# A change to a kernel

A Trainium2 kernel in Tile. Each change is traced through the code before it is run; then its result is given, and at the end why.

## The inputs

From the reference program:

~~~python
D_MODEL = 1024
BATCH = 1
SEQ = 1024
DEPTH = 2
MIX_WIDTH = D_MODEL
M_HEADS = 4
M_HEAD_DIM = (MIX_WIDTH // 2) // M_HEADS
M_WIDTH = M_HEADS * M_HEAD_DIM
A_HEADS = 8
A_HEAD_DIM = (MIX_WIDTH - M_WIDTH) // A_HEADS
A_WIDTH = A_HEADS * A_HEAD_DIM
D_FF = 4 * D_MODEL
CONV_WIDTH = 5
M_CHUNK = 64
DILATED_PATTERNS = ((128, 1), (512, 4), (2048, 16))
BAND_BLOCK = 64
ROPE_THETA = 10000.0
NORM_EPS = 1e-6
NEG_INF = -1e30
IN_SPLITS = (M_WIDTH, M_WIDTH, M_WIDTH, M_WIDTH, 2 * M_HEADS, 2 * M_HEADS, A_WIDTH, A_WIDTH, A_WIDTH)
IN_WIDTH = 4 * M_WIDTH + 4 * M_HEADS + 3 * A_WIDTH
kernel_name = "hybrid_mlstm_dilated_attn_encoder"
_drawn_inputs = setup_inputs
def setup_inputs(seed: int = 0) -> dict:
    key = jax.random.key(seed)
    ks = jax.random.split(key, 13)
    f32 = jnp.float32
    nrm = lambda k, shape: jax.random.normal(k, shape, f32)
    x = nrm(ks[0], (BATCH, SEQ, D_MODEL))
    norm1_g = 1.0 + 0.02 * nrm(ks[1], (DEPTH, D_MODEL))
    w_in = nrm(ks[2], (DEPTH, D_MODEL, IN_WIDTH)) * D_MODEL ** -0.5
    conv_w = nrm(ks[3], (DEPTH, CONV_WIDTH, 2 * M_WIDTH)) * CONV_WIDTH ** -0.5
    gate_i_b = 0.1 * nrm(ks[4], (DEPTH, 2 * M_HEADS))
    gate_f_b = (jnp.tile(jnp.linspace(3.0, 6.0, M_HEADS, dtype=f32), 2)[None, :]
                + 0.1 * nrm(ks[5], (DEPTH, 2 * M_HEADS)))
    head_norm_g = 1.0 + 0.02 * nrm(ks[6], (DEPTH, M_WIDTH))
    w_out = nrm(ks[7], (DEPTH, MIX_WIDTH, D_MODEL)) * MIX_WIDTH ** -0.5
    norm2_g = 1.0 + 0.02 * nrm(ks[8], (DEPTH, D_MODEL))
    w_up = nrm(ks[9], (DEPTH, D_MODEL, D_FF)) * D_MODEL ** -0.5
    w_down = nrm(ks[10], (DEPTH, D_FF, D_MODEL)) * D_FF ** -0.5
    final_g = 1.0 + 0.02 * nrm(ks[11], (D_MODEL,))
    return {"x": x, "norm1_g": norm1_g, "w_in": w_in, "conv_w": conv_w,
            "gate_i_b": gate_i_b, "gate_f_b": gate_f_b, "head_norm_g": head_norm_g,
            "w_out": w_out, "norm2_g": norm2_g, "w_up": w_up, "w_down": w_down,
            "final_g": final_g}
def setup_inputs(seed=0):
    import zlib
    import numpy as np
    out = dict(_drawn_inputs(seed))
    spreads = {}
    factors = {'norm1_g': 3.377,
     'gate_i_b': 25.262,
     'head_norm_g': 5.574,
     'final_g': 8.077,
     'norm2_g': 3.002}
    for name, (base, spread) in spreads.items():
        noise = np.random.default_rng([zlib.crc32(name.encode()), seed]).standard_normal(out[name].shape)
        drawn = base * np.exp(spread * noise) if base else spread * noise
        out[name] = __import__('jax').numpy.asarray(drawn.astype(out[name].dtype))
    for name, factor in factors.items():
        out[name] = (out[name] * factor).astype(out[name].dtype)
    return out
~~~

## The kernel

This version passes the check below. Parts that the changes do not touch are left out, as marked.

~~~python
import math
import numpy as np
import concourse.bacc as bacc
import concourse.bass as bass
import concourse.tile as tile
from concourse import mybir
from concourse.bass_utils import run_bass_kernel_spmd
from concourse.masks import make_identity
F32 = mybir.dt.float32
F32R = mybir.dt.float32r
AF = mybir.ActivationFunctionType
ALU = mybir.AluOpType
AX = mybir.AxisListType
PSUM = bass.MemoryType.PSUM
P = 128
D = 1024
S = 1024
KD = D // P
HALF = 512
DEPTH = 2
MH = 4
AH = 8
FF = 4096
NFF = FF // P
FCH = 8
NCH = NFF // FCH
NC = S // P
EPS = 1e-6
NEG = -1e30
KSCALE = 1.0 / math.sqrt(128.0)
def bc(ap, shape):
    return ap.to_broadcast(shape)
class Trunk:
    def __init__(self, tc, a, out):
        self.tc = tc
        self.nc = tc.nc
        self.a = a
        self.out = out
    def order(self, pool, tags):
        for tag, w, bufs in tags:
            pool.tile([P, w], F32, name=f"{tag}_", tag=tag, bufs=bufs)
    def tables(self, after):
        with self.tc.issue_after(after.ins):
            self.nc.scalar.preload_act_table_set("natural_log_exp_and_others")
    def ya(self, name, shape=(P, S), dt=F32):
        pool, tag = self.pools[self.L % 2]
        return pool.tile(list(shape), dt, name=name, tag=tag, bufs=KD)
    def yb(self, name, shape=(P, S), dt=F32):
        pool, tag = self.pools[1 - self.L % 2]
        return pool.tile(list(shape), dt, name=name, tag=tag, bufs=KD)
    def wload(self, src):
        raw = self.wp.tile([P, 4, P], F32, name="wr", tag="wr", bufs=3)
        self.nc.sync.dma_start(raw, src)
        return self.wsplit(raw)
    def wsplit(self, raw):
        nc = self.nc
        with self.tc.high_priority(400):
            wh = self.wp.tile([P, 4, P], F32R, name="wh", tag="wh", bufs=3)
            nc.scalar.copy(wh, raw)
            wl = self.wp.tile([P, 4, P], F32R, name="wl", tag="wl", bufs=3)
            nc.gpsimd.tensor_tensor(out=wl, in0=raw, in1=wh.bitcast(F32), op=ALU.subtract)
        return wh, wl
    def mm3(self, ps, w, j, xhl, t, start, stop):
        wh, wl = w
        xh, xl = xhl
        sl = slice(t * HALF, (t + 1) * HALF)
        nc = self.nc
        nc.tensor.matmul(ps, wh[:, j, :], xh[:, sl], start=start, stop=False)
        nc.tensor.matmul(ps, wh[:, j, :], xl[:, sl], start=False, stop=False)
        nc.tensor.matmul(ps, wl[:, j, :], xh[:, sl], start=False, stop=stop)
    def pj2(self):
        return [self.pj.tile([P, HALF], F32, name="pj", tag="pj", bufs=3) for _ in range(2)]
    def sumsq(self, acc, x, t, first):
        nc = self.nc
        sl = slice(t * HALF, (t + 1) * HALF)
        if first:
            nc.scalar.activation(acc[:, sl], x, AF.Square)
        else:
            sq = self.nrm.tile([P, HALF], F32, name="sq", tag="sq", bufs=2)
            nc.scalar.activation(sq, x, AF.Square)
            (nc.gpsimd, nc.vector)[t].tensor_tensor(out=acc[:, sl], in0=acc[:, sl], in1=sq, op=ALU.add)
    def rsqrt(self, r, v, tmp):
        nc = self.nc
        nc.scalar.activation(r, v, AF.Ln)
        nc.scalar.activation(r, r, AF.Exp, scale=-0.5)
        nc.vector.scalar_tensor_tensor(out=tmp, in0=r, scalar=-0.5, in1=r, op0=ALU.mult, op1=ALU.mult)
        nc.vector.tensor_tensor(out=tmp, in0=tmp, in1=v, op=ALU.mult)
        nc.vector.scalar_tensor_tensor(out=r, in0=tmp, scalar=1.5, in1=r, op0=ALU.add, op1=ALU.mult)
    def rms_half(self, r, acc, t):
        nc = self.nc
        sl = slice(t * HALF, (t + 1) * HALF)
        ps = self.pj.tile([P, HALF], F32, name="pj", tag="pj", bufs=3)
        nc.tensor.matmul(ps, self.ones, acc[:, sl], start=True, stop=True)
        v = self.nrm.tile([P, HALF], F32, name="sq", tag="sq", bufs=2)
        nc.scalar.activation(v, ps, AF.Identity, scale=1.0 / D, bias=self.eps)
        tmp = self.nrm.tile([P, HALF], F32, name="sq", tag="sq", bufs=2)
        self.rsqrt(r[:, sl], v, tmp)
    def rms(self, acc):
        nc = self.nc
        r = self.nrm.tile([P, S], F32, name="r", tag="r", bufs=2)
        for t in range(2):
            self.rms_half(r, acc, t)
        return r
    def norm(self, xT, g, order, cuts):
        nc = self.nc
        acc = self.nrm.tile([P, S], F32, name="acc", tag="r", bufs=2)
        hs = [None] * KD
        for d in order:
            hi = self.hlp.tile([P, S], F32R, name="hh", tag="hh", bufs=KD)
            lo = self.yb("hl", dt=F32R)
            for a, b in zip(cuts, cuts[1:]):
                nc.scalar.activation(hi[:, a:b], xT[d][:, a:b], AF.Copy, scale=g[:, d:d + 1])
                nc.vector.scalar_tensor_tensor(out=lo[:, a:b], in0=xT[d][:, a:b], scalar=g[:, d:d + 1],
                                               in1=hi[:, a:b].bitcast(F32), op0=ALU.mult, op1=ALU.subtract)
            for t in range(2):
                self.sumsq(acc, xT[d][:, t * HALF:(t + 1) * HALF], t, d == order[0])
            hs[d] = hi, lo
        return hs, acc
    def evac_r(self, out, ps, r, t):
        with self.tc.high_priority(400):
            self.nc.vector.tensor_tensor(out=out, in0=ps, in1=r[:, t * HALF:(t + 1) * HALF], op=ALU.mult)
    def proj(self, L, n, hs):
        ps = self.pj2()
        for i in range(2):
            w = self.wload(self.a["w_in"][L, n, :, 4 * i:4 * i + 4])
            for t in range(2):
                for j in range(4):
                    k = 4 * i + j
                    self.mm3(ps[t], w, j, hs[k], t, k == 0, k == KD - 1)
        return ps
    def gates(self, L, hs, acc, pl, order):
        nc = self.nc
        n_ = [0]
        def T():
            n_[0] += 1
            tag, bufs = (("G", 7),)[0]
            return pl.tile([P, S], F32, name=f"g{n_[0]}", tag=tag, bufs=bufs)
        ps = [self.mx.tile([P, HALF], F32, name="ps", tag="s", bufs=2) for _ in range(2)]
        ws = self.ws0 or [self.wload(self.a["w_in"][L, 0, :, 4 * i:4 * i + 4]) for i in range(2)]
        for k in order:
            for t in range(2):
                self.mm3(ps[t], ws[k // 4], k % 4, hs[k], t, k == order[0], k == order[-1])
        self.ws0 = None
        ws = [self.wload(self.a["w_in"][L, 1, :, 4 * i:4 * i + 4]) for i in range(2)]
        self.ahead = self.pj2()
        for t in range(2):
            if t == 1:
                r = self.rms(acc)
            for k in range(KD):
                self.mm3(self.ahead[t], ws[k // 4], k % 4, hs[k], t, k == 0, k == KD - 1)
        rsF, rsB, ngF, ngB = [self.ya("rs") for _ in range(4)]
        for t_, base, col, val in ((rsF, 1.0, 0, 0.0), (rsB, 1.0, P - 1, 0.0),
                                   (ngF, 0.0, 0, NEG), (ngB, 0.0, P - 1, NEG)):
            nc.gpsimd.memset(t_, base)
# ... lines 155 to 179 left out
        MF, MB = y, u
# ... lines 181 to 183 left out
        MT = self.ya("MT")
        nc.scalar.activation(MB, MB, AF.Copy, scale=mB)
        nc.vector.scalar_tensor_tensor(out=MT, in0=MF, scalar=mF, in1=MB, op0=ALU.mult, op1=ALU.add)
        def tiny(w=NC):
            n_[0] += 1
            return pl.tile([P, w], F32, name=f"t{n_[0]}", tag=f"t{n_[0]}")
# ... lines 190 to 215 left out
        nat = self.gnat.tile([P, 3, NC, 8], F32, name="nat", tag="nat", bufs=1)
        for i, src in enumerate((e, w, fl)):
            pt = self.mx.tile([P, NC, 32], F32, name="pt", tag="s", bufs=2)
# ... lines 219 to 222 left out
    def m_proj(self, L, h, hs, r, mp):
        nc = self.nc
        base = 1 + 4 * h
        so = mp.tile([P, S], F32, name="so", tag=f"so{h % 2}", bufs=1)
        ps, self.ahead = self.ahead or self.proj(L, base, hs), None
        for t in range(2):
            self.evac_r(so[:, t * HALF:(t + 1) * HALF], ps[t], r, t)
        qk = []
        for i in range(2):
            ps = self.proj(L, base + 1 + i, hs)
            z = mp.tile([P, S + 4], F32, name="z", tag="z", bufs=3)
# ... lines 234 to 237 left out
            c = mp.tile([P, S], F32, name="c", tag="qk", bufs=4)
# ... lines 239 to 244 left out
        last = None
        for c, eng in zip(qk[::-1], (nc.vector, nc.gpsimd)):
            sg = mp.tile([P, S + 4], F32, name="sg", tag="z", bufs=3)
            if last is None:
                last = nc.scalar.activation(sg[:, 0:S], c, AF.Sigmoid)
            else:
                with self.tc.issue_after(last.ins):
                    last = nc.scalar.activation(sg[:, 0:S], c, AF.Sigmoid)
            eng.tensor_tensor(out=c, in0=c, in1=sg[:, 0:S], op=ALU.mult)
        with self.tc.issue_after(last.ins):
            last = nc.scalar.activation(so, so, AF.Sigmoid)
        self.tables(last)
        ps = self.proj(L, base + 3, hs)
        zv = mp.tile([P, S + 4], F32, name="zv", tag="z", bufs=3)
        for t in range(2):
            self.evac_r(zv[:, t * HALF:(t + 1) * HALF], ps[t], r, t)
        v1 = mp.tile([P, NC, P + 1], F32, name="v1", tag=f"v1{h % 2}", bufs=1)
        nc.gpsimd.memset(v1[:, :, P:P + 1], 1.0)
        for g in range(2):
            pt = self.mx.tile([P, 4, P], F32, name="pt", tag="s", bufs=2)
            for c in range(4):
                nc.tensor.transpose(pt[:, c], zv[:, (4 * g + c) * P:(4 * g + c + 1) * P], self.ident)
            nc.scalar.copy(v1[:, 4 * g:4 * g + 4, 0:P], pt)
        return qk[0], qk[1], so, v1
    def m_head(self, L, h, prj, gt, mp):
        nc = self.nc
        q, k, so, v1 = prj
        MT, inter, nat = gt
        G = lambda nm, shape: mp.tile(shape, F32, name=nm, tag="G", bufs=7)
        E, qi, dec = [], [], []
        for d in range(2):
            row = d * MH + h
            e = G("E", [P, NC, P])
            nc.vector.stream_shuffle(out=e.rearrange("p c t -> p (c t)"), in_=MT, mask=[row] * 32)
            nc.gpsimd.tensor_tensor(out=e, in0=e, in1=self.cm[:, d:d + 1].to_broadcast([P, NC, P]), op=ALU.add)
            nc.vector.tensor_tensor(out=e, in0=nat[:, 0, :, row:row + 1].to_broadcast([P, NC, P]), in1=e,
                                    op=ALU.subtract)
            nc.scalar.activation(e, e, AF.Exp)
            E.append(e)
            x = G("qi", [P, S])
            nc.vector.stream_shuffle(out=x, in_=inter, mask=[row] * 32)
            dc = mp.tile([P, NC], F32, name="dec", tag="dec", bufs=4)
            nc.vector.tensor_copy(dc, x[:, (P - 1 if d == 0 else 0)::P])
            qi.append(x)
            dec.append(dc)
        for d in range(2):
            nc.vector.scalar_tensor_tensor(out=qi[d], in0=q, scalar=KSCALE, in1=qi[d], op0=ALU.mult, op1=ALU.mult)
        kn = G("kn", [P, NC, P])
        for g in range(2):
            pt = self.mx.tile([P, 4, P], F32, name="pt", tag="s", bufs=2)
            for c in range(4):
                nc.tensor.transpose(pt[:, c], k[:, (4 * g + c) * P:(4 * g + c + 1) * P], self.ident)
            nc.scalar.copy(kn[:, 4 * g:4 * g + 4], pt)
        for g in range(2):
            pt = self.mx.tile([P, 4, P], F32, name="pt", tag="s", bufs=2)
            for c in range(4):
                sl = slice((4 * g + c) * P, (4 * g + c + 1) * P)
                nc.tensor.matmul(pt[:, c], k[:, sl], q[:, sl], start=True, stop=True)
            for d in range(2):
                nc.vector.scalar_tensor_tensor(out=E[d][:, 4 * g:4 * g + 4], in0=pt, scalar=KSCALE,
                                               in1=E[d][:, 4 * g:4 * g + 4], op0=ALU.mult, op1=ALU.mult)
        H = [G("H", [P, NC, P + 2])[:, :, 0:P + 1] for d in range(2)]
        C = [None, None]
        pn = [None, None]
        for i in range(NC):
            for d in range(2):
                row = d * MH + h
                c = i if d == 0 else NC - 1 - i
                if i % 3 == 0:
                    pn[d] = self.mx.tile([P, 3, P + 1], F32, name="pn", tag="o", bufs=2)
                ps = pn[d][:, i % 3]
                nc.tensor.matmul(ps, E[d][:, c], v1[:, c], start=True, stop=i == 0)
                if i > 0:
                    nc.tensor.matmul(ps, qi[d][:, c * P:(c + 1) * P], C[d], start=False, stop=True)
                if i % 3 == 2 or i == NC - 1:
                    n = i % 3 + 1
                    dst = H[d][:, c - n + 1:c + 1] if d == 0 else H[d][:, c:c + n][:, ::-1]
                    nc.scalar.copy(dst, pn[d][:, :n])
                if i < NC - 1:
                    wv = mp.tile([P, P + 1], F32, name="wv", tag="wv", bufs=3)
                    nc.scalar.activation(wv, v1[:, c], AF.Copy, scale=nat[:, 1, c, row:row + 1])
                    pk = self.mx.tile([P, P + 1], F32, name="pk", tag="t", bufs=1)
                    nc.tensor.matmul(pk, kn[:, c], wv, start=True, stop=True)
                    Cn = mp.tile([P, P + 1], F32, name="C", tag=f"C{d}", bufs=2)
                    if i == 0:
                        nc.vector.tensor_copy(Cn, pk)
                    else:
                        nc.vector.scalar_tensor_tensor(out=Cn, in0=C[d], scalar=dec[d][:, c:c + 1],
                                                       in1=pk, op0=ALU.mult, op1=ALU.add)
                    C[d] = Cn
        return H
    def m_tail(self, L, h, prj, gt, H, mp):
        nc = self.nc
        so, nat = prj[2], gt[2]
        for d in range(2):
            row = d * MH + h
            den = mp.tile([P, NC], F32, name="den", tag="den", bufs=2)
            nc.vector.scalar_tensor_tensor(out=den, in0=H[d][:, :, P], scalar=-1.0, in1=H[d][:, :, P],
                                           op0=ALU.mult, op1=ALU.max)
            nc.vector.tensor_tensor(out=den, in0=den, in1=nat[:, 2, :, row], op=ALU.max)
            nc.vector.reciprocal(den, den)
            (nc.vector, nc.gpsimd)[d].tensor_tensor(out=H[d][:, :, 0:P], in0=H[d][:, :, 0:P],
                                                    in1=den.unsqueeze(2).to_broadcast([P, NC, P]), op=ALU.mult)
        hsum = H[0][:, :, 0:P]
        nc.vector.tensor_tensor(out=hsum, in0=hsum, in1=H[1][:, :, 0:P], op=ALU.add)
        sq = H[1][:, :, 0:P]
        nc.scalar.activation(sq, hsum, AF.Square)
        v, rr, tmp = [mp.tile([P, NC], F32, name=f"v{i}", tag=f"v{i}", bufs=2) for i in range(3)]
        nc.vector.tensor_reduce(out=v, in_=sq, axis=AX.X, op=ALU.add)
        nc.vector.tensor_scalar(out=v, in0=v, scalar1=1.0 / P, scalar2=EPS, op0=ALU.mult, op1=ALU.add)
        self.rsqrt(rr, v, tmp)
        nc.vector.tensor_tensor(out=hsum, in0=hsum, in1=rr.unsqueeze(2).to_broadcast([P, NC, P]), op=ALU.mult)
        y = self.ytile(h)
        for g in range(2):
            pt = self.mx.tile([P, 4, P], F32, name="pt", tag="s", bufs=2)
            for c in range(4):
                nc.tensor.transpose(pt[:, c], hsum[:, 4 * g + c], self.ident)
            sl = slice(g * HALF, (g + 1) * HALF)
            nc.vector.scalar_tensor_tensor(out=y[g], in0=pt.rearrange("p c t -> p (c t)"),
                                           scalar=self.hg[:, L, h:h + 1], in1=so[:, sl],
                                           op0=ALU.mult, op1=ALU.mult)
    def ytile(self, k):
        if k % 2 == 0:
            for t in range(2):
                self.Y[k // 4][t].append(self.ya("y", (P, 2, HALF)))
        return [self.Y[k // 4][t][k % 4 // 2][:, k % 2] for t in range(2)]
    def rope(self, ps, tabs, dst, ap):
        nc = self.nc
        swap = [(i + 16) % 32 for i in range(32)]
        for t in range(2):
            sl = slice(t * HALF, (t + 1) * HALF)
            c = ap.tile([P, HALF], F32, name="rc", tag="rp", bufs=3)
            s = ap.tile([P, HALF], F32, name="rs", tag="rp", bufs=3)
            with self.tc.high_priority(400):
                nc.vector.tensor_tensor(out=c, in0=ps[t], in1=tabs[0][:, sl], op=ALU.mult)
                nc.vector.stream_shuffle(out=s, in_=ps[t], mask=swap)
            nc.gpsimd.tensor_tensor(out=s, in0=s, in1=tabs[1][:, sl], op=ALU.mult)
            o, view = dst(t)
            nc.vector.tensor_tensor(out=o, in0=view(c), in1=view(s), op=ALU.add)
    def a_kq(self, L, p, hs, tabs, ap):
        nc = self.nc
        base = 1 + 4 * MH + 3 * p
        W = S + P
        kk = ap.tile([P, W], F32, name="kk", tag=f"kk{p % 2}", bufs=1)
        nc.gpsimd.memset(kk[:, 0:64], 0.0)
        nc.gpsimd.memset(kk[:, S + 64:W], 0.0)
        ps = self.proj(L, base, hs)
        same = lambda x: x
        self.rope(ps, tabs, lambda t: (kk[:, 64 + t * HALF:64 + (t + 1) * HALF], same), ap)
        qq = ap.tile([P, S], F32, name="qq", tag=f"qq{p % 2}", bufs=1)
        ps = self.proj(L, base + 1, hs)
        q4 = qq.rearrange("p (T r i) -> p T i r", T=NC, r=4)
        nat = lambda x: x.rearrange("p (T i r) -> p T i r", T=4, r=4)
        self.rope(ps, tabs, lambda t: (q4[:, 4 * t:4 * t + 4], nat), ap)
        return qq, kk
    def a_v(self, L, p, hs, r, ap):
        nc = self.nc
        W = S + P
        vt = ap.tile([P, W], F32, name="vt", tag="vt", bufs=1)
        nc.gpsimd.memset(vt[:, 0:64], 0.0)
        nc.gpsimd.memset(vt[:, S + 64:W], 0.0)
        ps = self.proj(L, 3 + 4 * MH + 3 * p, hs)
        for t in range(2):
            self.evac_r(vt[:, 64 + t * HALF:64 + (t + 1) * HALF], ps[t], r, t)
        v1 = ap.tile([P, NC + 1, P], F32, name="v1", tag="v1", bufs=1)
        v23 = ap.tile([P, 8, P], F32, name="v23", tag="v23", bufs=1)
        jobs = [(v1, i, vt[:, i * P:(i + 1) * P]) for i in range(NC + 1)]
        jobs += [(v23, 2 * rr + jt, vt[:, 64 + 512 * jt + rr:64 + 512 * (jt + 1):4]) for rr in range(4) for jt in range(2)]
        for lo, n in ((0, 4), (4, 4), (8, 1), (9, 4), (13, 4)):
            pt = self.mx.tile([P, 4, P], F32, name="pt", tag="t", bufs=2)
            for i in range(n):
                nc.tensor.transpose(pt[:, i], jobs[lo + i][2], self.ident)
            dst, j = jobs[lo][0], jobs[lo][1]
            nc.scalar.copy(dst[:, j:j + n], pt[:, :n])
        return v1, v23
    def a_pair(self, p, qk, v, ap):
        nc = self.nc
        (qq, kk), (v1, v23) = qk, v
        y = self.ytile(MH + p)
        p23 = [ap.tile([P, 2, 4, NC, 32], F32, name=f"p23{h}", tag=f"p23{h}", bufs=1) for h in range(2)]
        late = None
        def take1(T, o1, p1s):
            for b in range(2):
                for g in range(4):
                    gp = slice(32 * g, 32 * g + 32)
                    nc.tensor.matmul(o1[gp, T % 4], v1[:, T + b, gp], p1s[g // 2][:, b], start=b == 0, stop=b == 1)
            if T % 4 == 3:
                yv = y[T // 4].rearrange("p (T i r) -> p T r i", T=4, r=4)
                ov = o1.rearrange("p T (r i) -> p T r i", r=4)
                for i in range(4):
                    nc.scalar.copy(yv[:, i], ov[:, i])
        for T in range(NC):
            pss = [self.mx.tile([P, 2, 256], F32, name="ps", tag="s", bufs=2) for _ in range(2)]
            for h in range(2):
                hp = slice(64 * h, 64 * h + 64)
                nc.tensor.matmul(pss[h][:, 1], qq[hp, T * P:(T + 1) * P], kk[hp, T * P:T * P + 256],
                                 start=True, stop=True)
            for h in range(2):
                hp = slice(64 * h, 64 * h + 64)
                for r in range(4):
                    nc.tensor.matmul(pss[h][32 * r:32 * r + 32, 0], qq[hp, T * P + 32 * r:T * P + 32 * r + 32],
                                     kk[hp, 64 + r:64 + S:4], start=True, stop=True)
            if late:
                take1(*late)
            if T % 4 == 0:
                o1 = self.mx.tile([P, 4, P], F32, name="o1", tag="o", bufs=1)
            p1s = []
            for h in range(2):
                sm = ap.tile([P, 2, 256], F32, name="sm", tag="sm", bufs=3)
                nm, l = [ap.tile([P, 1], F32, name=n_, tag=n_, bufs=4) for n_ in ("nm", "l")]
                b0 = 32 * (NC - 1 - T)
                a0 = 480 + 256 * (2 if T == 0 else 0 if T == NC - 1 else 1)
                mk = self.am[:, b0:b0 + 2 * (a0 - b0)].rearrange("p (g w) -> p g w", g=2)[:, :, 0:256]
                nc.vector.tensor_tensor_reduce(out=sm, in0=pss[h], in1=mk, op0=ALU.add, op1=ALU.min, scale=-0.125,
                                               scalar=3e38, accum_out=nm)
                nc.scalar.activation(sm, sm, AF.Exp, scale=-1.0, bias=nm, accum_out=l)
                nc.vector.reciprocal(l, l)
                nc.vector.tensor_scalar(out=sm, in0=sm, scalar1=l, scalar2=None, op0=ALU.mult)
                pt = self.mx.tile([P, 4, P], F32, name="pt", tag="t", bufs=2)
                smf = sm.rearrange("p g w -> p (g w)")
                for i in range(4):
                    nc.tensor.transpose(pt[:, i], smf[:, i * P:(i + 1) * P], self.ident)
                p1 = ap.tile([P, 2, P], F32, name="p1", tag="p1", bufs=4)
                nc.scalar.copy(p1, pt[:, 2:4])
                nc.vector.tensor_copy(p23[h][:, :, :, T], pt[:, 0:2].rearrange("p j (r i) -> p j r i", r=4))
                p1s.append(p1)
            late = T, o1, p1s
        take1(*late)
        for g in range(2):
            o2 = self.mx.tile([P, 2, 256], F32, name="o2", tag="o", bufs=1)
            for rr in range(2):
                r = 2 * g + rr
                for jt in range(2):
                    for g4 in range(4):
                        gp = slice(32 * g4, 32 * g4 + 32)
                        nc.tensor.matmul(o2[gp, rr], v23[:, 2 * r + jt, gp],
                                         p23[g4 // 2][:, jt, r].rearrange("p T i -> p (T i)"),
                                         start=jt == 0, stop=jt == 1)
            for t in range(2):
                yg = y[t].rearrange("p (j r) -> p r j", r=4)[:, 2 * g:2 * g + 2]
                nc.vector.tensor_tensor(out=yg, in0=o2[:, :, t * P:(t + 1) * P], in1=yg, op=ALU.add)
    def layer(self, L, xT):
        tc, nc, a = self.tc, self.nc, self.a
        self.L = L
        order = (0, 1, 2, 3, 4, 5, 6, 7) if L == 0 else (1, 3, 5, 7, 0, 2, 4, 6)
        hs, acc = self.norm(xT, self.g1[:, L], order, (0, S) if L == 0 else (0, HALF, S))
        if L > 0:
            for d in range(KD):
                nc.gpsimd.dma_start(self.xd[:, d], xT[d])
        self.Y = [[[], []], [[], []]]
        with tc.tile_pool(name=f"mx{L}", bufs=1, space=PSUM, reuse_waits="tile") as self.mx:
            with tc.tile_pool(name=f"mp{L}", bufs=1, reuse_waits="tile") as mp:
                self.order(mp, (("z", S + 4, 3), ("so0", S, 1), ("v10", S + NC, 1), ("so1", S, 1),
                                ("v11", S + NC, 1), ("qk", S, 4), ("G", S + 2 * NC, 7)))
                r, gt = self.gates(L, hs, acc, mp, order)
                pend = None
                for h in range(MH):
                    prj = self.m_proj(L, h, hs, r, mp)
                    if pend is not None:
                        self.m_tail(*pend)
                    if h == MH - 1:
                        tabs = [self.ya("tab") for _ in range(2)]
                        for i in range(2):
                            nc.gpsimd.dma_start(tabs[i], a["rope"][:, i])
                            nc.gpsimd.tensor_tensor(out=tabs[i], in0=tabs[i], in1=r, op=ALU.mult)
                    pend = (L, h, prj, gt, self.m_head(L, h, prj, gt, mp), mp)
                self.m_tail(*pend)
        with tc.tile_pool(name=f"ax{L}", bufs=1, space=PSUM, reuse_waits="tile") as self.mx:
            with tc.tile_pool(name=f"ap{L}", bufs=1, reuse_waits="tile") as ap:
                self.order(ap, (("rp", HALF, 3), ("kk0", S + P, 1), ("qq0", S, 1), ("vt", S + P, 1)))
                self.am = ap.tile([P, 1792], F32, name="am", tag="am")
                nc.gpsimd.dma_start(self.am, a["am"])
                qk = self.a_kq(L, 0, hs, tabs, ap)
                for p in range(AH // 2):
                    v = self.a_v(L, p, hs, r, ap)
                    nxt = self.a_kq(L, p + 1, hs, tabs, ap) if p + 1 < AH // 2 else None
                    self.a_pair(p, qk, v, ap)
                    qk = nxt
        with tc.tile_pool(name=f"up{L}", bufs=1, reuse_waits="tile") as self.up:
            self.order(self.up, (("u2", HALF, 4), ("wb", HALF, 4)))
            x2 = [self.yb("x2") for _ in range(KD)]
            for o in range(KD):
                nc.gpsimd.dma_start(x2[o], (a["x"] if L == 0 else self.xd)[:, o])
            early = self.out_early(L, x2)
            with tc.tile_pool(name=f"dn{L}", bufs=1, space=PSUM, reuse_waits="tile") as self.dn:
                acc, op = self.out_proj(early)
                for c in range(NCH):
                    u, op = self.up_proj(L, c, acc, op)
                    op = self.down_proj(L, c, x2, u, op)
        return x2
    def parts(self, src):
        nc = self.nc
        hi, lo = [self.hlp.tile([P, 2, HALF], F32R, name="b", tag="hh", bufs=KD) for _ in range(2)]
        nc.scalar.copy(hi, src)
        nc.vector.tensor_tensor(out=lo, in0=src, in1=hi.bitcast(F32), op=ALU.subtract)
        return hi, lo
    def operand(self, b):
        return [self.parts(x) for x in b]
    def tsum(self, T, a, b, op):
        for j in range(2):
            self.nc.vector.tensor_tensor(out=T[j], in0=a[j], in1=b[j], op=op)
        return self.operand(T)
    def fetch(self, tag, src, m, h):
        if tag == "wa":
            w = [self.wp.tile([P, 4, P], F32, name="wr", tag="wr", bufs=3) for _ in range(3)]
            w.append(self.up.tile([P, 4, P], F32, name="wa", tag="wa"))
        else:
            w = [self.up.tile([P, 4, P], F32, name=tag, tag=tag, bufs=4) for _ in range(4)]
        for q in range(4):
            self.nc.sync.dma_start(w[q], src(q, m, h))
        return w
    def wsum(self, w, out, a, b, op):
        for q in range(4):
            (self.nc.gpsimd, self.nc.vector)[q % 2].tensor_tensor(out=w[out][q], in0=w[a][q], in1=w[b][q], op=op)
    def products(self, ws, parts):
        nc = self.nc
        res = []
        for w in ws:
            self.turn = (self.turn + 1) % 8
            if self.turn < 3 or self.dn is None:
                ps = self.pj.tile([P, HALF], F32, name="pj", tag="pj", bufs=3)
            else:
                ps = self.dn.tile([P, HALF], F32, name="ph", tag="ph", bufs=5)
            wh, wl = self.wsplit(w)
            for k in range(4):
                hi, lo = [x[:, k % 2] for x in parts[k // 2]]
                nc.tensor.matmul(ps, wh[:, k, :], hi, start=k == 0, stop=False)
                nc.tensor.matmul(ps, wh[:, k, :], lo, start=False, stop=False)
                nc.tensor.matmul(ps, wl[:, k, :], hi, start=False, stop=k == 3)
            res.append(ps)
        return res
    def add(self, out, a, b):
        self.nc.vector.tensor_tensor(out=out, in0=a, in1=b, op=ALU.add)
    def seven(self, src, B, op, take, nxt, early=None):
# ... lines 579 to 583 left out
        else:
            w[1, 0] = self.fetch(near, src, 1, 0)
            T = [self.up.tile([P, 2, HALF], F32, name="T", tag="T", bufs=2) for _ in range(2)]
        w[1, 1] = self.fetch(far, src, 1, 1)
        (B11, B12), (B21, B22) = B
        if not early:
            ps = self.products(w[0, 0], op)
        self.wsum(w, (1, 0), (0, 0), (1, 0), ALU.subtract)
        op = self.tsum(T, B22, B12, ALU.subtract)
        if not early:
            take(1, ps)
        ps = self.products(w[1, 0], op)
# ... lines 596 to 598 left out
        ps = self.products(w[1, 0], op)
        op = self.tsum(T, B21, T, ALU.subtract)
        if not early:
            self.wsum(w, (0, 0), (1, 0), (0, 0), ALU.add)
        take(6, ps)
        ps = self.products(w[1, 1], op)
        w[0, 1] = self.fetch(far, src, 0, 1)
        if not early:
            op = self.tsum(T, B12, B11, ALU.subtract)
            take(4, ps)
            ps = self.products(w[0, 0], op)
        op = self.operand(B21)
        take(4 if early else 5, ps)
        ps = self.products(w[0, 1], op)
        self.wsum(w, (1, 0), (0, 1), (1, 0), ALU.subtract)
        op = self.operand(B22)
        take(2, ps)
        ps = self.products(w[1, 0], op)
        op = nxt()
        take(3, ps)
        return op
    def into(self, x2, fin, early=False):
        u2 = [self.up.tile([P, HALF], F32, name="u2", tag="u2", bufs=4) for _ in range(4)]
        u3 = []
        X = lambda m, t, q: x2[2 * q + m][:, t * HALF:(t + 1) * HALF]
        ends = {4: (1, 0), 2: (0, 0), 3: (0, 1), 6 if early else 5: (1, 1)}
        def take(n, ps):
            if n == 7:
                u3.extend(self.up.tile([P, HALF], F32, name="u3", tag="u3", bufs=4) for _ in range(4))
            for q in range(4):
# ... lines 629 to 632 left out
                if n in (6, 7):
                    self.add(u3[q], ps[q], (u2 if n == 7 else u3)[q])
                if n == 6:
                    self.add(u2[q], ps[q], u2[q])
# ... lines 637 to 650 left out
    def out_early(self, L, x2):
# ... lines 652 to 654 left out
        T = [self.nrm.tile([P, 2, HALF], F32, name="T", tag="r", bufs=2) for _ in range(2)]
        acc, seen = [], [0, 0]
        def fin(o, t):
            if not acc:
                acc.append(self.nrm.tile([P, S], F32, name="acc", tag="r", bufs=2))
                self.B = [[[self.ya("B", (P, 2, HALF)) for _ in range(2)] for _ in range(2)] for _ in range(2)]
            x = x2[o][:, t * HALF:(t + 1) * HALF]
            nc.scalar.activation(self.B[o // 4][t][o % 4 // 2][:, o % 2], x, AF.Copy, scale=self.g2[:, L, o:o + 1])
            self.sumsq(acc[0], x, t, seen[t] == 0)
            seen[t] += 1
        take = self.into(x2, fin, True)
        (B11, B12), _ = self.Y
        op = self.operand(B11)
        ps = []
        for q in range(4):
            w = self.wp.tile([P, 4, P], F32, name="wr", tag="wr", bufs=3)
# ... lines 671 to 675 left out
        ps = []
        for q in range(4):
            w = self.wp.tile([P, 4, P], F32, name="wr", tag="wr", bufs=3)
# ... lines 679 to 683 left out
    def out_proj(self, early):
        src, take, rest, acc = early
        op = self.seven(src, self.Y, None, take, lambda: None, rest)
        return acc[0], self.operand(self.B[0][0])
    def up_proj(self, L, c, acc, op):
        nc = self.nc
        u = [[[self.up.tile([P, 2, HALF], F32, name="u", tag="u", bufs=8) for _ in range(2)] for _ in range(2)]
             for _ in range(2)]
        C = lambda m, t, q: u[m][t][q // 2][:, q % 2]
        def out(m, t):
            for x in u[m][t]:
                r = self.r2[:, t * HALF:(t + 1) * HALF].unsqueeze(1).to_broadcast([P, 2, HALF])
                nc.vector.scalar_tensor_tensor(out=x, in0=x, scalar=0.0, in1=r, op0=ALU.max, op1=ALU.mult)
                nc.scalar.activation(x, x, AF.Square)
# ... lines 698 to 719 left out
    def down_proj(self, L, c, x2, u, op):
        last = c + 1 == NCH
        take = self.into(x2, self.final(x2) if last and L == DEPTH - 1 else None)
        return self.seven(lambda q, m, h: self.a["w_down"][L, 2 * c + h, 2 * q + m], u, op, take,
                          lambda: None if last else self.operand(self.B[0][0]))
    def final(self, x2):
        nc = self.nc
        acc, r = [self.nrm.tile([P, S], F32, name=n, tag="r", bufs=2) for n in ("acc", "r")]
        seen = [0, 0]
        def fin(o, t):
            sl = slice(t * HALF, (t + 1) * HALF)
            x = x2[o][:, sl]
            self.sumsq(acc, x, t, seen[t] == 0)
            nc.scalar.activation(x, x, AF.Copy, scale=self.gf[:, o:o + 1])
            seen[t] += 1
            if seen[t] == KD:
                self.rms_half(r, acc, t)
                for o in range(KD):
                    x = x2[o][:, sl]
                    (nc.gpsimd if o % 3 == 2 else nc.vector).tensor_tensor(out=x, in0=x, in1=r[:, sl], op=ALU.mult)
                    nc.sync.dma_start(self.out[:, o, sl], x)
        return fin
    def run(self):
        tc, nc, a = self.tc, self.nc, self.a
        nc.scalar.preload_act_table_set("natural_log_exp_and_others")
        with tc.tile_pool(name="cst", bufs=1) as cp, tc.tile_pool(name="wp", bufs=1) as self.wp, \
                tc.tile_pool(name="hl", bufs=1) as self.hlp, tc.tile_pool(name="yx", bufs=1) as yxp, \
                tc.tile_pool(name="nrm", bufs=1) as self.nrm, tc.tile_pool(name="gnat", bufs=1) as self.gnat, \
                tc.tile_pool(name="pj", bufs=1, space=PSUM) as self.pj:
            self.L, self.pools = 0, ((yxp, "yx"), (self.hlp, "hl"))
            def const(nm, shape):
                t = cp.tile(shape, F32, name=nm, tag=nm)
                nc.gpsimd.dma_start(t, a[nm])
                return t
# ... lines 754 to 766 left out
            self.ident = cp.tile([P, P], F32, name="ident", tag="ident")
            make_identity(nc, self.ident)
            self.ones = cp.tile([P, P], F32, name="ones", tag="ones")
            nc.vector.memset(self.ones, 1.0)
            self.eps = cp.tile([P, 1], F32, name="eps", tag="eps")
# ... lines 772 to 782 left out
    rope = np.stack([np.cos(ang), np.sin(ang) * sgn[:, None]], 1).astype(np.float32)
# ... lines 784 to 796 left out
def w_in_columns():
    mq, mk, mv, mo, mi, mf = 0, 512, 1024, 1536, 2048, 2056
    aq, ak, av = 2064, 2576, 3088
    c = np.arange(P)
    cols = [mi + c % 16]
    for h in range(MH):
        cols += [b + h * P + c for b in (mo, mq, mk, mv)]
    quad, row = c // 32, c % 32
    rot = (quad // 2) * 64 + (row // 16) * 32 + (quad % 2) * 16 + row % 16
    for p in range(AH // 2):
        cols += [ak + p * P + rot, aq + p * P + rot, av + p * P + c]
    return cols
# ... lines 809 to 811 left out
    w_in = f["w_in"][:, :, cat(w_in_columns())]
# ... lines 813 to 828 left out
def kernel(**inputs):
    arrays = arrange(inputs)
    nc = bacc.Bacc("TRN2", target_bir_lowering=False, num_devices=1)
    a = {k: nc.dram_tensor(k, v.shape, mybir.dt.from_np(v.dtype), kind="ExternalInput").ap()
         for k, v in arrays.items()}
    out = nc.dram_tensor("out", (P, KD, S), F32, kind="ExternalOutput").ap()
    with tile.TileContext(nc) as tc:
        Trunk(tc, a, out).run()
    res = run_bass_kernel_spmd(nc, [arrays], core_ids=[0])
    o = np.asarray(res.results[0]["out"])
    return np.ascontiguousarray(o.transpose(1, 0, 2).reshape(D, S).T)[None]
~~~

## The check

Each version is built for the chip and then run in the instruction-level simulator with its race detector on. The run must end, and the outputs must be finite and agree with the reference within bounds. A version can fail by a data race, a semaphore race, a deadlock, NaN or inf, wrong values, a read of memory that it has not written, or a refusal by the build. The simulator fills memory that was never written with NaN and refuses most reads of bytes that still belong to an earlier tile. Tile gives a tile its slot at its first write; tiles of one tag take their slots in the order in which the code first writes them, while other ready work may be reordered; a deadlock over slots is found when the kernel is built. The race detector takes semaphore waits and drains, with what follows from them, as order. Queue order serves between TensorE's matmuls and transposes, except in the row-tile case below; on another engine it does not order a compute instruction's write after an earlier compute instruction's read, whatever the distance. It also counts as data races, when nothing orders them, two engines on one PSUM bank and 32-partition quadrant, reads included; two matmuls from different row tiles of one tiling mode into one bank and quadrant; and two Pool instructions in which different Q7 cores both read or both write the same 16 partitions, the cores being counted from each operand's start partition. A wait on an engine's compute instruction covers its earlier compute instructions. Most reads of SBUF or PSUM bytes last written under another tensor's name are refused, padding included.

## Change 1, to the kernel above

~~~diff
--- before.py
+++ after.py
@@ -1,4 +1,5 @@
 import math
+from contextlib import contextmanager
 import numpy as np
 import concourse.bacc as bacc
 import concourse.bass as bass
@@ -24,6 +25,7 @@
 NFF = FF // P
 FCH = 8
 NCH = NFF // FCH
+FILL = 5
 NC = S // P
 EPS = 1e-6
 NEG = -1e30
@@ -372,40 +374,66 @@
         nc = self.nc
         swap = [(i + 16) % 32 for i in range(32)]
         for t in range(2):
-            sl = slice(t * HALF, (t + 1) * HALF)
             c = ap.tile([P, HALF], F32, name="rc", tag="rp", bufs=3)
             s = ap.tile([P, HALF], F32, name="rs", tag="rp", bufs=3)
             with self.tc.high_priority(400):
-                nc.vector.tensor_tensor(out=c, in0=ps[t], in1=tabs[0][:, sl], op=ALU.mult)
+                nc.vector.tensor_tensor(out=c, in0=ps[t], in1=tabs[0][t], op=ALU.mult)
                 nc.vector.stream_shuffle(out=s, in_=ps[t], mask=swap)
-            nc.gpsimd.tensor_tensor(out=s, in0=s, in1=tabs[1][:, sl], op=ALU.mult)
+            nc.gpsimd.tensor_tensor(out=s, in0=s, in1=tabs[1][t], op=ALU.mult)
             o, view = dst(t)
             nc.vector.tensor_tensor(out=o, in0=view(c), in1=view(s), op=ALU.add)
-    def a_kq(self, L, p, hs, tabs, ap):
+    @contextmanager
+    def in_order(self):
+        traced = self.nc.cur_bb.bb.instructions
+        start = len(traced)
+        yield
+        last = None
+        for ins in traced[start:]:
+            if ins.engine == mybir.EngineType.PE:
+                if last is not None:
+                    self.tc.add_manual_dep(ins, last.name, mybir.DependencyInfo(
+                        mybir.DependencyClass.NoSync, mybir.DependencyReason.DATA), reason="in_order")
+                last = ins
+    def a_proj(self, L, n, hs, ps):
+        ps += self.pj2()
+        for i in range(2):
+            w = self.wload(self.a["w_in"][L, n, :, 4 * i:4 * i + 4])
+            for t in range(2):
+                for j in range(4):
+                    k = 4 * i + j
+                    self.mm3(ps[t], w, j, hs[k], t, k == 0, k == KD - 1)
+                    if k < KD - 1 or t == 0:
+                        yield
+    def a_qkv(self, L, p, hs, r, tabs, ap, res):
         nc = self.nc
         base = 1 + 4 * MH + 3 * p
         W = S + P
         kk = ap.tile([P, W], F32, name="kk", tag=f"kk{p % 2}", bufs=1)
         nc.gpsimd.memset(kk[:, 0:64], 0.0)
         nc.gpsimd.memset(kk[:, S + 64:W], 0.0)
-        ps = self.proj(L, base, hs)
+        ps = []
+        yield from self.a_proj(L, base, hs, ps)
         same = lambda x: x
         self.rope(ps, tabs, lambda t: (kk[:, 64 + t * HALF:64 + (t + 1) * HALF], same), ap)
+        yield
         qq = ap.tile([P, S], F32, name="qq", tag=f"qq{p % 2}", bufs=1)
-        ps = self.proj(L, base + 1, hs)
+        ps = []
+        yield from self.a_proj(L, base + 1, hs, ps)
         q4 = qq.rearrange("p (T r i) -> p T i r", T=NC, r=4)
         nat = lambda x: x.rearrange("p (T i r) -> p T i r", T=4, r=4)
         self.rope(ps, tabs, lambda t: (q4[:, 4 * t:4 * t + 4], nat), ap)
-        return qq, kk
-    def a_v(self, L, p, hs, r, ap):
-        nc = self.nc
-        W = S + P
+        yield
         vt = ap.tile([P, W], F32, name="vt", tag="vt", bufs=1)
         nc.gpsimd.memset(vt[:, 0:64], 0.0)
         nc.gpsimd.memset(vt[:, S + 64:W], 0.0)
-        ps = self.proj(L, 3 + 4 * MH + 3 * p, hs)
+        ps = []
+        yield from self.a_proj(L, base + 2, hs, ps)
         for t in range(2):
             self.evac_r(vt[:, 64 + t * HALF:64 + (t + 1) * HALF], ps[t], r, t)
+        res += [qq, kk, vt]
+        yield
+    def a_vt(self, vt, ap, fill):
+        nc = self.nc
         v1 = ap.tile([P, NC + 1, P], F32, name="v1", tag="v1", bufs=1)
         v23 = ap.tile([P, 8, P], F32, name="v23", tag="v23", bufs=1)
         jobs = [(v1, i, vt[:, i * P:(i + 1) * P]) for i in range(NC + 1)]
@@ -416,13 +444,17 @@
                 nc.tensor.transpose(pt[:, i], jobs[lo + i][2], self.ident)
             dst, j = jobs[lo][0], jobs[lo][1]
             nc.scalar.copy(dst[:, j:j + n], pt[:, :n])
+            fill(1)
         return v1, v23
-    def a_pair(self, p, qk, v, ap):
-        nc = self.nc
-        (qq, kk), (v1, v23) = qk, v
+    def a_pair(self, p, qkv, ap, more, before):
+        nc = self.nc
+        qq, kk, vt = qkv
         y = self.ytile(MH + p)
         p23 = [ap.tile([P, 2, 4, NC, 32], F32, name=f"p23{h}", tag=f"p23{h}", bufs=1) for h in range(2)]
         late = None
+        def fill(n):
+            for _ in range(n):
+                next(more, None)
         def take1(T, o1, p1s):
             for b in range(2):
                 for g in range(4):
@@ -433,6 +465,24 @@
                 ov = o1.rearrange("p T (r i) -> p T r i", r=4)
                 for i in range(4):
                     nc.scalar.copy(yv[:, i], ov[:, i])
+        def rest(fill):
+            take1(*late)
+            fill(3)
+            for g in range(2):
+                o2 = self.mx.tile([P, 2, 256], F32, name="o2", tag="o", bufs=1)
+                for rr in range(2):
+                    r = 2 * g + rr
+                    for jt in range(2):
+                        for g4 in range(4):
+                            gp = slice(32 * g4, 32 * g4 + 32)
+                            nc.tensor.matmul(o2[gp, rr], v23[:, 2 * r + jt, gp],
+                                             p23[g4 // 2][:, jt, r].rearrange("p T i -> p (T i)"),
+                                             start=jt == 0, stop=jt == 1)
+                for t in range(2):
+                    yg = y[t].rearrange("p (j r) -> p r j", r=4)[:, 2 * g:2 * g + 2]
+                    nc.vector.tensor_tensor(out=yg, in0=o2[:, :, t * P:(t + 1) * P], in1=yg, op=ALU.add)
+                if g == 0:
+                    fill(3)
         for T in range(NC):
             pss = [self.mx.tile([P, 2, 256], F32, name="ps", tag="s", bufs=2) for _ in range(2)]
             for h in range(2):
@@ -444,11 +494,7 @@
                 for r in range(4):
                     nc.tensor.matmul(pss[h][32 * r:32 * r + 32, 0], qq[hp, T * P + 32 * r:T * P + 32 * r + 32],
                                      kk[hp, 64 + r:64 + S:4], start=True, stop=True)
-            if late:
-                take1(*late)
-            if T % 4 == 0:
-                o1 = self.mx.tile([P, 4, P], F32, name="o1", tag="o", bufs=1)
-            p1s = []
+            sms = []
             for h in range(2):
                 sm = ap.tile([P, 2, 256], F32, name="sm", tag="sm", bufs=3)
                 nm, l = [ap.tile([P, 1], F32, name=n_, tag=n_, bufs=4) for n_ in ("nm", "l")]
@@ -460,8 +506,21 @@
                 nc.scalar.activation(sm, sm, AF.Exp, scale=-1.0, bias=nm, accum_out=l)
                 nc.vector.reciprocal(l, l)
                 nc.vector.tensor_scalar(out=sm, in0=sm, scalar1=l, scalar2=None, op0=ALU.mult)
+                sms.append(sm)
+            if late:
+                take1(*late)
+            elif before:
+                before(fill)
+            if T == 0:
+                v1, v23 = self.a_vt(vt, ap, fill)
+            else:
+                fill(FILL)
+            if T % 4 == 0:
+                o1 = self.mx.tile([P, 4, P], F32, name="o1", tag="o", bufs=1)
+            p1s = []
+            for h in range(2):
                 pt = self.mx.tile([P, 4, P], F32, name="pt", tag="t", bufs=2)
-                smf = sm.rearrange("p g w -> p (g w)")
+                smf = sms[h].rearrange("p g w -> p (g w)")
                 for i in range(4):
                     nc.tensor.transpose(pt[:, i], smf[:, i * P:(i + 1) * P], self.ident)
                 p1 = ap.tile([P, 2, P], F32, name="p1", tag="p1", bufs=4)
@@ -469,20 +528,9 @@
                 nc.vector.tensor_copy(p23[h][:, :, :, T], pt[:, 0:2].rearrange("p j (r i) -> p j r i", r=4))
                 p1s.append(p1)
             late = T, o1, p1s
-        take1(*late)
-        for g in range(2):
-            o2 = self.mx.tile([P, 2, 256], F32, name="o2", tag="o", bufs=1)
-            for rr in range(2):
-                r = 2 * g + rr
-                for jt in range(2):
-                    for g4 in range(4):
-                        gp = slice(32 * g4, 32 * g4 + 32)
-                        nc.tensor.matmul(o2[gp, rr], v23[:, 2 * r + jt, gp],
-                                         p23[g4 // 2][:, jt, r].rearrange("p T i -> p (T i)"),
-                                         start=jt == 0, stop=jt == 1)
-            for t in range(2):
-                yg = y[t].rearrange("p (j r) -> p r j", r=4)[:, 2 * g:2 * g + 2]
-                nc.vector.tensor_tensor(out=yg, in0=o2[:, :, t * P:(t + 1) * P], in1=yg, op=ALU.add)
+        for _ in more:
+            pass
+        return rest
     def layer(self, L, xT):
         tc, nc, a = self.tc, self.nc, self.a
         self.L = L
@@ -503,10 +551,14 @@
                     if pend is not None:
                         self.m_tail(*pend)
                     if h == MH - 1:
-                        tabs = [self.ya("tab") for _ in range(2)]
+                        cos = self.nrm.tile([P, S], F32, name="cos", tag="r", bufs=2)
+                        tabs = [[cos[:, t * HALF:(t + 1) * HALF] for t in range(2)],
+                                [self.nrm.tile([P, HALF], F32, name="sin", tag="sq", bufs=2) for _ in range(2)]]
                         for i in range(2):
-                            nc.gpsimd.dma_start(tabs[i], a["rope"][:, i])
-                            nc.gpsimd.tensor_tensor(out=tabs[i], in0=tabs[i], in1=r, op=ALU.mult)
+                            for t in range(2):
+                                sl = slice(t * HALF, (t + 1) * HALF)
+                                nc.gpsimd.dma_start(tabs[i][t], a["rope"][:, i, sl])
+                                nc.gpsimd.tensor_tensor(out=tabs[i][t], in0=tabs[i][t], in1=r[:, sl], op=ALU.mult)
                     pend = (L, h, prj, gt, self.m_head(L, h, prj, gt, mp), mp)
                 self.m_tail(*pend)
         with tc.tile_pool(name=f"ax{L}", bufs=1, space=PSUM, reuse_waits="tile") as self.mx:
@@ -514,12 +566,16 @@
                 self.order(ap, (("rp", HALF, 3), ("kk0", S + P, 1), ("qq0", S, 1), ("vt", S + P, 1)))
                 self.am = ap.tile([P, 1792], F32, name="am", tag="am")
                 nc.gpsimd.dma_start(self.am, a["am"])
-                qk = self.a_kq(L, 0, hs, tabs, ap)
-                for p in range(AH // 2):
-                    v = self.a_v(L, p, hs, r, ap)
-                    nxt = self.a_kq(L, p + 1, hs, tabs, ap) if p + 1 < AH // 2 else None
-                    self.a_pair(p, qk, v, ap)
-                    qk = nxt
+                qkv = []
+                for _ in self.a_qkv(L, 0, hs, r, tabs, ap, qkv):
+                    pass
+                rest = None
+                with self.in_order():
+                    for p in range(AH // 2 - 1):
+                        nxt = []
+                        rest = self.a_pair(p, qkv, ap, self.a_qkv(L, p + 1, hs, r, tabs, ap, nxt), rest)
+                        qkv = nxt
+                self.a_pair(AH // 2 - 1, qkv, ap, iter(()), rest)(lambda n: None)
         with tc.tile_pool(name=f"up{L}", bufs=1, reuse_waits="tile") as self.up:
             self.order(self.up, (("u2", HALF, 4), ("wb", HALF, 4)))
             x2 = [self.yb("x2") for _ in range(KD)]
~~~

### Trace

1. Hunks in order.
 - Import of `contextmanager`; constant `FILL = 5`.
 - `rope`: tables read as `tabs[0][t]` and `tabs[1][t]` instead of column slices.
 - `in_order`: new; manual edges between PE instructions.
 - `a_proj` and `a_qkv`: generators replacing, in the attention code, the calls of `proj`, `a_kq` and the first half of `a_v`. Tags `pj`, `wr`/`wh`/`wl`, `rp`, `kk{p%2}`, `qq{p%2}`, `vt`.
 - `a_vt`: the transposes, tags `v1`, `v23`, PSUM `t`, with `fill(1)` after each group.
 - `a_pair`: softmax of both heads before `take1`, fills between; the tail becomes `rest`, run inside the next pair.
 - `layer`: tables move from `ya` to `nrm` tags `r` and `sq`; new pair loop.

2. Tables. `cos` is [P, 1024] in tag `r`, bufs=2. Earlier tiles there are `acc` and `r`. Can `cos` get a slot while `r` lives on? `acc` is last read by the two `rms_half` matmuls in `gates`, far before `h == MH - 1`, so `cos` takes its slot. Bytes: the DMA fills both halves from `a["rope"][:, i, sl]`, and the multiply by `r[:, sl]` follows on the same half. The stack on axis 1 makes `rope` [P, 2, S], so the slice is [P, 512] on both sides. All operands of the Pool multiply are in SBUF.

3. `sin`: two [P, 512] tiles in tag `sq`, bufs=2, so both slots are held until the last rope of p = 3. Does anything need `sq` in that interval? Users printed are `sumsq` and `rms_half`. `m_head` and `m_tail` use `mp` tags (`v0`..`v2`, `den`). `m_proj(3)`, whose middle is left out, is called before the tables. The attention code has no `sq`. The next users are in `out_early`, `fin` calling `sumsq`, traced after every rope. No circular wait.

4. `out_early` takes two `T` tiles in tag `r`. These need both `r` and `cos` released. Their last readers are `evac_r` and `rope` in `a_qkv(3)`, exhausted by `for _ in more` inside pair 2. The new demand is met by instructions traced earlier.

5. `ya` slots. Up to the tables: `MT`, `inter` (where it lives is left out) and four `y` tiles from k = 0 and 2. Formerly two `tab` tiles filled the remainder, and k = 6 would have needed them back. k = 6 is first written in pair 2 at T = 4, now possibly before the last rope of p = 3. Would that wait on a later read? With the tables gone from `ya`, eight `y` tiles are the whole demand once `MT` and `inter` die after `m_head(3)`. Eight slots, eight tiles. The suspicion closes on `cos = self.nrm.tile(...)`.

6. Generator counts. `a_proj` has 16 `mm3` calls and yields after all but the last: 15. The yield after `rope` or `evac_r` makes 16 per projection, 48 in total. Advance 1 does the `kk` memsets and the first `mm3`; advance 17 allocates `qq`; advance 33 does the `vt` memsets. Pair 0: five fills in `a_vt`, 7 × 5 = 35 later, 40; the final loop does the rest. Pairs 1 and 2: 6 in `rest`, 5, 35, total 46, then the loop. `res += [qq, kk, vt]` precedes the last yield, so `nxt` has three entries before `qq, kk, vt = qkv`.

7. `vt`, bufs=1. The new `vt` is first written at advance 33. The old one is read only by `a_vt` at T = 0, which ends at advance 5 in pair 0 or 11 in later pairs. Old reads are therefore traced first.

8. `kk` and `qq`. In pair 1, the first advance occurs in `rest` of pair 0 and writes `kk0` for p = 2. Old `kk0` was read by the scores of pair 0, all traced before pair 1. Pair 1 reads `kk1`. `qq` follows the same parity. Every column of `kk` is written: 0:64, 64:1088, 1088:1152.

9. `v1`, `v23`, `p23`, all bufs=1. The old pair still reads them in `rest`: `take1` for T = 7 and the `o2` matmuls. New writes: `a_vt` comes after `before(fill)`, and `p23` is first written by the `tensor_copy` at T = 0, later still. `p1`, bufs=4: the T = 7 pair is consumed in `rest` before two new ones are written. Are closures mixed? `v1`, `late`, `y` and `p23` belong to each call of `a_pair`, and `rest` reads its own call's final values, `late` being (7, o1, p1s). Assigning `v1` at T = 0 precedes the first `take1` at T = 1.

10. PSUM tag `o`, bufs=1, pair 1: old `o1` gets T = 7 and is copied out by four scalar copies; `o2` g=0, two vector adds, `o2` g=1, adds; then new `o1` after `a_vt`. At T = 4 `take1` of T = 3 copies out first, then a new `o1`. Each user is done before the next in trace order. Adds in `rest` read `y[1]` only after those copies wrote it.

11. Tag `s`: two `pss` per T, read by `tensor_tensor_reduce` before the next T. Tag `t`: five `pt` in `a_vt`, two per T, each copied out. Tag `sm`, bufs=3: at T = 1, h = 0 takes the spare slot, and h = 1 needs the h = 0 tile of T = 0, whose transposes are traced in T = 0. `nm` and `l` have four for two per T. Banks stay 2 + 2 + 1 + 3 = 8.

12. `pj`, bufs=3. Only one generator is live at a time. The second projection's `ps[1]` needs the first's `ps[0]`, evacuated by the rope traced in advance 16. Its `rp` tiles number four over three slots, the first freed by the add of t = 0. All earlier in trace.

13. Do open groups in `pj` suffer from other matmuls between their steps? The Trainium skill's PSUM page says a starting matmul clears bits over its own 2 KiB bank and written quadrants only. `pj` tiles have their own banks, and each group starts only with k == 0, so sums survive. `take1` and the `o2` groups are never split by a fill.

14. Row tiles: h = 0 contracts partitions 0–63 into `pss[0]`, h = 1 contracts 64–127 into `pss[1]`, two separate banks. A bank reused by the other half at the next T passes through the vector read with its wait. The inserted `mm3` calls use full 128 rows in `pj` banks.

15. `in_order`. Each PE instruction gets an edge to the previous traced PE instruction's name. Is the direction right? `add_manual_dep(ins, last.name, ...)` matches the form of `issue_after`, an edge to the earlier one from the later one. Every edge goes backward in trace, so these edges alone form no cycle. Could a NoSync edge stand in for a needed wait? Neighbouring PE instructions from different row tiles write different banks, and TensorE matmuls complete in program order per the skill's TensorE page. Whether `cur_bb.bb.instructions` is a live list is builder behaviour; an empty slice would leave only looser order, which steps 7 to 12 do not depend on.

16. Context managers: no `yield` lies inside `high_priority`; `wsplit`, `rope` and `evac_r` close theirs first. The last pair gets `iter(())` and its `rest` gets a no-op fill, so all `y` tiles are finished before the `ax` pools close.

17. Steps 2 to 5 and 7 to 12 show that, taken in trace order, the slots they trace are freed by earlier instructions, which rules out a slot cycle among them. Arithmetic is unchanged: same products, same scale by `r`. The riskiest new access is the deferred read of `v1`, `v23` and `p23` in `rest`, closed by `before(fill)` standing before `self.a_vt(vt, ap, fill)`. What remains is the builder's handling of the manual edges. The forecast is a pass.

Verdict before the run: it passes the check (chance of passing: 87 in 100).

### Result

The version passed the check.

## Why change 1 passed

A near version deadlocked:

~~~text
DeadlockException: Deadlock detected!
Tile x2_5252 (needed by I-5260, InstDMACopy from kernel.py::580) is waiting for a slot of tag 'hl' of pool 'hl' (bufs=8); all of that tag's slots are held by hl_135, hl_141, hl_151, hl_161, hl_171, hl_181, hl_191, hl_201.
Tile b_5274 (needed by I-5276, InstTensorCopy from kernel.py::591) is waiting for a slot of tag 'hh' of pool 'hl' (bufs=8); all of that tag's slots are held by hh_134, hh_140, hh_150, hh_160, hh_170, hh_180, hh_190, hh_200.
Tile T_5269 (needed by I-5359, InstTensorTensor from kernel.py::598) is waiting for a slot of tag 'r' of pool 'nrm' (bufs=2); all of that tag's slots are held by T_5268, r_311.
[cut]
~~~

From that version to this one:

~~~diff
--- before.py
+++ after.py
@@ -375,11 +375,10 @@
         swap = [(i + 16) % 32 for i in range(32)]
         for t in range(2):
-            sl = slice(t * HALF, (t + 1) * HALF)
             c = ap.tile([P, HALF], F32, name="rc", tag="rp", bufs=3)
             s = ap.tile([P, HALF], F32, name="rs", tag="rp", bufs=3)
             with self.tc.high_priority(400):
-                nc.vector.tensor_tensor(out=c, in0=ps[t], in1=tabs[0][:, sl], op=ALU.mult)
+                nc.vector.tensor_tensor(out=c, in0=ps[t], in1=tabs[0][t], op=ALU.mult)
                 nc.vector.stream_shuffle(out=s, in_=ps[t], mask=swap)
-            nc.gpsimd.tensor_tensor(out=s, in0=s, in1=tabs[1][:, sl], op=ALU.mult)
+            nc.gpsimd.tensor_tensor(out=s, in0=s, in1=tabs[1][t], op=ALU.mult)
             o, view = dst(t)
             nc.vector.tensor_tensor(out=o, in0=view(c), in1=view(s), op=ALU.add)
@@ -553,8 +552,12 @@
                         self.m_tail(*pend)
                     if h == MH - 1:
-                        tabs = [self.ya("tab") for _ in range(2)]
+                        cos = self.nrm.tile([P, S], F32, name="cos", tag="r", bufs=2)
+                        tabs = [[cos[:, t * HALF:(t + 1) * HALF] for t in range(2)],
+                                [self.nrm.tile([P, HALF], F32, name="sin", tag="sq", bufs=2) for _ in range(2)]]
                         for i in range(2):
-                            nc.gpsimd.dma_start(tabs[i], a["rope"][:, i])
-                            nc.gpsimd.tensor_tensor(out=tabs[i], in0=tabs[i], in1=r, op=ALU.mult)
+                            for t in range(2):
+                                sl = slice(t * HALF, (t + 1) * HALF)
+                                nc.gpsimd.dma_start(tabs[i][t], a["rope"][:, i, sl])
+                                nc.gpsimd.tensor_tensor(out=tabs[i][t], in0=tabs[i][t], in1=r[:, sl], op=ALU.mult)
                     pend = (L, h, prj, gt, self.m_head(L, h, prj, gt, mp), mp)
                 self.m_tail(*pend)
~~~

The fragile place is the `ya` tag, `bufs=KD` = 8. `ytile` takes two tiles at each even k. By k = 4 six are held, and k = 6 needs the last two slots.

In pair 2 `take1` of T = 3, traced in trip T = 4, first writes `y[0]`, after 6 + 5 + 15 = 26 advances. The `qq` rope of p = 3 comes at advance 32, in the fill of T = 5. The version that passed takes its tables with `cos = self.nrm.tile(...)` and `sin` under tag `sq`, so `y` has its slots.

The near version had `tabs = [self.ya("tab") for _ in range(2)]`. Its `y` copy waits for the tables' last rope. Single-slot `o1` waits for that copy, and `in_order` puts the remaining `mm3` calls, which the rope needs, behind the `o1` matmuls: a cycle.

The printed message shows its wake: `hl`, `hh` and `r_311` are still held because `a_qkv` for p = 3 never ends. The line for the `y` tile is likely in the cut part. The deciding rule, a slot is refilled only after its last reader, is Tile's, seen in the message. The kernel before the change also held tables in `ya`, but traced `a_kq(L, p + 1, ...)` before `a_pair`.

On a chip. No chip run of this version is shown, and a pass in the simulator leaves that open.

The trace in hindsight. The forecast was right. Step 5 decided it: it placed the k = 6 write at T = 4 of pair 2, possibly ahead of the last rope, and closed that on the tables leaving `ya`. It did not spell out how `o1` and `in_order` would make that a cycle; step 6's counts supply advances 26 and 32. The place of `inter` in step 5 rested on left-out lines, step 15 left the live instruction list to the builder, and step 17 the handling of manual edges. The pass settles that these edges form no cycle with the tables in `nrm`, and that tags `r` and `sq` could carry them.

To carry over. When a producer is interleaved into a consumer's loop under a forced engine order, count for each shared tag whether a new tile's first write now comes before the last read of the tile whose slot it needs.
